# A change to a kernel

A Trainium2 kernel in raw Bass. Each change is traced through the code before it is run; then its result is given, and at the end why.

## The inputs

From the reference program:

~~~python
D_MODEL = 1024
BATCH = 1
SEQ = 1024
DEPTH = 1
MEM_LEN = 256
NORM_EPS = 1e-5
D_FF = 2816
SSD_WIDTH = D_MODEL // 2
DIFF_WIDTH = D_MODEL - SSD_WIDTH
SSD_HEAD_DIM = 64
SSD_HEADS = SSD_WIDTH // SSD_HEAD_DIM
SSD_GROUPS = 2
SSD_STATE = 128
SSD_CONV = 5
SSD_CHUNK = 128
SSD_CONV_DIM = SSD_WIDTH + 2 * SSD_GROUPS * SSD_STATE
DIFF_HEADS = 4
DIFF_HEAD_DIM = DIFF_WIDTH // (2 * DIFF_HEADS)
DIFF_V_DIM = 2 * DIFF_HEAD_DIM
ROPE_THETA = 500000.0
ROPE_DIM = DIFF_HEAD_DIM // 4
Q_BLOCK = 128
XATTN_HEADS = 4
XATTN_HEAD_DIM = D_MODEL // XATTN_HEADS
IN_SSD = SSD_WIDTH + SSD_CONV_DIM + 2 * SSD_HEADS
IN_DIFF = 3 * DIFF_WIDTH
D_IN_PROJ = IN_SSD + IN_DIFF
kernel_name = "hybrid_ssd_diffattn_macaron_encoder"
~~~

The reference program's inputs, by name, type and shape:

~~~text
x: float32 [1, 1024, 1024]
mem: float32 [1, 256, 1024]
ffn1_norm_g: float32 [1, 1024]
ffn1_w_gate: float32 [1, 1024, 2816]
ffn1_w_up: float32 [1, 1024, 2816]
ffn1_w_down: float32 [1, 2816, 1024]
mix_norm_g: float32 [1, 1024]
w_in: float32 [1, 1024, 3088]
conv_w: float32 [1, 5, 1024]
conv_b: float32 [1, 1024]
dt_bias_fwd: float32 [1, 8]
dt_bias_bwd: float32 [1, 8]
A_log_fwd: float32 [1, 8]
A_log_bwd: float32 [1, 8]
D_skip: float32 [1, 8]
ssd_norm_g: float32 [1, 512]
lambda_q1: float32 [1, 64]
lambda_k1: float32 [1, 64]
lambda_q2: float32 [1, 64]
lambda_k2: float32 [1, 64]
diff_subln_g: float32 [1, 128]
w_out: float32 [1, 1024, 1024]
xattn_norm_g: float32 [1, 1024]
mem_norm_g: float32 [1, 1024]
xattn_w_q: float32 [1, 1024, 1024]
xattn_w_kv: float32 [1, 1024, 2048]
xattn_w_o: float32 [1, 1024, 1024]
ffn2_norm_g: float32 [1, 1024]
ffn2_w_gate: float32 [1, 1024, 2816]
ffn2_w_up: float32 [1, 1024, 2816]
ffn2_w_down: float32 [1, 2816, 1024]
final_norm_g: float32 [1024]
~~~

## The kernel

This version passes the check below. Parts that the changes do not touch are left out, as marked.

~~~python
from contextlib import ExitStack
import concourse.bass as bass
import numpy as np
from concourse import mybir
F32 = mybir.dt.float32
F32R = mybir.dt.float32r
ACT = mybir.ActivationFunctionType
ALU = mybir.AluOpType
AX = mybir.AxisListType
P = 128
D = 1024
KT = D // P
S = 1024
HALF = 512
TC = S // P
# ... lines 16 to 19 left out
HD = 64
AH = 4
M = 256
LAMBDA_INIT = 0.8 - 0.6
# ... lines 24 to 30 left out
IDENT, ONES, TRIF, TRIB, ROPEP = (128 * i for i in range(5))
INV1024, INV256, INV128 = 640, 641, 642
NCST = 643
class Steps:
    def __init__(self, eng, sem):
        self.eng, self.sem, self.n = eng, sem, 0
    def mark(self, instruction):
        instruction.then_inc(self.sem, 1)
        self.n = self.n + 1
    def wait(self):
        self.eng.wait_ge(self.sem, self.n)
    def done(self, instruction):
        self.mark(instruction)
        self.wait()
def build(nc, xT, memT, par_d, cst_d, rope_d, wgu1, wd1, wgu2, wd2, w_in, w_dt, w_out, w_q, w_kv, w_o, out, dbg=None, stop=None):
# ... lines 46 to 53 left out
    X, _ = place("X", [P, KT, S], F32)
    XH, XH0 = place("XH", [P, KT, S], F32R)
    XL, XL0 = place("XL", [P, KT, S], F32R)
    RB, _ = place("RB", [P, S], F32)
# ... lines 58 to 67 left out
    hid_h, _ = place("hid_h", [P, 2, S], F32R)
    hid_l, _ = place("hid_l", [P, 2, S], F32R)
    T0 = at[0]
    tg, _ = place("tg", [P, 2, HALF], F32)
    tsl, _ = place("tsl", [P, 2, HALF], F32)
    tu, _ = place("tu", [P, 2, HALF], F32)
    ta, _ = place("ta", [P, 2, HALF], F32)
    assert at[0] <= nc.sbuf_usable_end, at[0]
    sq, _ = place("sq", [P, 2, S], F32, T0)
    ssum, _ = place("ssum", [P, S], F32, T0 + 2 * S * 4)
# ... lines 78 to 81 left out
    conv_acc, _ = place("conv_acc", [P, 2, S], F32, HOLE)
    rope, _ = place("rope", [P, 2, S], F32, HOLE)
    memX, _ = place("memX", [P, KT, M], F32, HOLE)
    Z0 = o_gl + 8192
    xbc, _ = place("xbc", [P, KT, S], F32, Z0)
    zy, _ = place("zy", [P, 4, S], F32, Z0 + 32768)
    vo, _ = place("vo", [P, 4, S], F32, Z0 + 49152)
    craw, _ = place("craw", [P, S + 8], F32, Z0 + 65536)
    o_small = Z0 + 65536 + 4 * (S + 8)
# ... lines 91 to 99 left out
    def inH(name, shape, dt_=F32):
        t, o = place(name, shape, dt_, H0[0])
        H0[0] = o + -(-int(np.prod(shape[1:])) * 4 // 32) * 32
        assert H0[0] <= XH0 + 65536, name
        return t
    stage = inH("stage", [P, 2, KT, P])
    a_c = inH("a_c", [P, 2, 16])
    xs_n = inH("xs_n", [P, 2, NH, HD])
    b_n = inH("b_n", [P, 2, 2, P])
    xdt = inH("xdt", [P, 2, 2, NH, HD])
    xw = inH("xw", [P, NH, HD])
    arg1 = inH("arg1", [P, NH, P])
    arg2 = inH("arg2", [P, NH, P])
    ecum = [inH("ecum0", [P, 2, NH, P]),
            place("ecum1", [P, 2, NH, P], F32, HOLE)[0]]
    cb = inH("cb", [P, 2, 2, P])
    carry = inH("carry", [P, 2, NH * HD])
    pbc = inH("pbc", [P, 2, NH * HD])
# ... lines 118 to 124 stand in the diff
    att = inH("att", [P, 2, S])
# ... lines 126 to 131 stand in the diff
    g_out, _ = place("g_out", [P, 16], F32, Z0 + 65536 + 1024)
    qx, _ = place("qx", [P, KT, S], F32, Z0)
    kv, _ = place("kv", [P, 16, M], F32, Z0 + 32768)
    mem_h, _ = place("mem_h", [P, KT, M], F32R, Z0 + 49152)
    mem_l, _ = place("mem_l", [P, KT, M], F32R, Z0 + 57344)
    RM, _ = place("RM", [P, M], F32, Z0 + 65536 + 2048)
    rm, _ = place("rm", [P, 3, 2], F32, Z0 + 65536 + 3072)
    H0[0] = XH0
    cq_h, cq_l = (inH(n, [P, 2, S], F32R) for n in ("cq_h", "cq_l"))
    ck_h, ck_l = (inH(n, [P, 2, M], F32R) for n in ("ck_h", "ck_l"))
    cv_c = inH("cv_c", [P, 2, M])
    cv_h, cv_l = (inH(n, [P, 2, M], F32R) for n in ("cv_h", "cv_l"))
    cp = inH("cp", [P, 4, M])
    cpT_h, cpT_l = (inH(n, [P, 2, S], F32R) for n in ("cpT_h", "cpT_l"))
    cst_ = inH("cstat", [P, 2, 8])
    gsq, _ = place("gsq", [P, KT, S], F32, Z0)
    sq_m, _ = place("sq_m", [P, 2, S], F32, Z0)
    ssum_m, _ = place("ssum_m", [P, S], F32, Z0 + 8192)
    msq, _ = place("msq", [P, KT, M], F32, XL0 + 16384)
    ident = cst[:, IDENT:IDENT + P]
# ... lines 152 to 154 left out
    x_spill = nc.dram_tensor("x_spill", (P, KT, S), F32, kind="Internal").ap()
    with ctx:
        PS = ctx.enter_context(nc.psum_tensor("PS", [P, 8, HALF], F32))
        sems = {}
        def sem(name):
            if name not in sems:
                sems[name] = ctx.enter_context(nc.semaphore(name))
            return sems[name]
        s_par, s_cst, s_x, s_wdt, s_rope, s_mem = (sem(n) for n in ("s_par", "s_cst", "s_x", "s_wdt", "s_rope", "s_mem"))
        s_gu = [sem(f"s_gu{i}") for i in range(2)]
        s_wd = [sem(f"s_wd{i}") for i in range(2)]
        s_wp = [sem(f"s_wp{i}") for i in range(2)]
        s_spill, s_out = sem("s_spill"), sem("s_out")
        s_back = [sem(f"s_back{i}") for i in range(4)]
        gu_hi, gu_lo, gu_used, wd_hi, wd_lo = (sem(n) for n in ("gu_hi", "gu_lo", "gu_used", "wd_hi", "wd_lo"))
        unit_done, unit_free, tg_done, silu_done, ta_done = (sem(n) for n in ("unit_done", "unit_free", "tg_done", "silu_done", "ta_done"))
        hid_hi, hid_lo, down_done = (sem(n) for n in ("hid_hi", "hid_lo", "down_done"))
        x_done, x_hi, x_lo = (sem(n) for n in ("x_done", "x_hi", "x_lo"))
        sq_done, sq_added = sem("sq_done"), sem("sq_added")
        rs_done, rs_inv, rn_done, rb_done, r_ready = (sem(n) for n in ("rs_done", "rs_inv", "rn_done", "rb_done", "r_ready"))
        wp_hi, wp_lo, blk_done, blk_free = (sem(n) for n in ("wp_hi", "wp_lo", "blk_done", "blk_free"))
        conv_done, conv_silu, swap_done, qk_ready = (sem(n) for n in ("conv_done", "conv_silu", "swap_done", "qk_ready"))
        wdt_done, dt_done, dt_out = (sem(n) for n in ("wdt_done", "dt_done", "dt_out"))
        sp_step, sp_act, cum_done = (sem(n) for n in ("sp_step", "sp_act", "cum_done"))
        stage_done, nat_tr, nat_done, xw_done, st_done, pb_done = (sem(n) for n in ("stage_done", "nat_tr", "nat_done", "xw_done", "st_done", "pb_done"))
        rows_done, arg_done, e_done, ecum_done, xdt_done, cdec_done = (sem(n) for n in ("rows_done", "arg_done", "e_done", "ecum_done", "xdt_done", "cdec_done"))
        cb_done, cb_used, m_done, y_done, y_out, carry_done = (sem(n) for n in ("cb_done", "cb_used", "m_done", "y_done", "y_out", "carry_done"))
# ... lines 182 to 189 stand in the diff
        msq_done, msum_done, mrow_done, minv_done, mroot_done, mspread_done, mr_done, mem_hi, mem_lo = (sem(n) for n in (
            "msq_done", "msum_done", "mrow_done", "minv_done", "mroot_done", "mspread_done", "mr_done", "mem_hi", "mem_lo"))
        c_hi, c_lo, cv_copied, cv_tr, cv_hi, cv_lo = (sem(n) for n in ("c_hi", "c_lo", "cv_copied", "cv_tr", "cv_hi", "cv_lo"))
        cs_done, cnm_done, cexp_done, cnorm_done, cp_tr, cp_hi, cp_lo, cpv_done, co_done = (sem(n) for n in (
            "cs_done", "cnm_done", "cexp_done", "cnorm_done", "cp_tr", "cp_hi", "cp_lo", "cpv_done", "co_done"))
        fin_done = sem("fin_done")
        dve_own, pool_own = sem("dve_own"), sem("pool_own")
        block = ctx.enter_context(nc.Block())
        def squares_of(n):
            return (sq_m, ssum_m) if n in (2, 3) else (sq, ssum)
        def chunk(c):
            return bass.ds(c * P, P) if not isinstance(c, int) else slice(c * P, (c + 1) * P)
        def one(j):
            return bass.ds(j, 1)
        @block.sync
        def _(sp):
            sp.dma_start(par[:], par_d).then_inc(s_par, 16)
            sp.dma_start(X[:], xT).then_inc(s_x, 16)
            sp.dma_start(cst[:], cst_d).then_inc(s_cst, 16)
            def ffn_loads(f, wgu, wd):
# ... lines 210 to 218 left out
                with sp.Fori(1, PAIRS) as i:
                    for c in range(2):
                        sp.wait_ge(gu_lo, i * 8 + (4 * (c0 + c - 1)))
                        sp.dma_start(wgu_raw[:, c], wgu[one(i * 2 + c)].rearrange("o p k w n -> (o p) k w n")).then_inc(s_gu[c], 16)
                        sp.wait_ge(wd_lo, i * 2 + (c0 + c - 1))
                        sp.dma_start(wd_raw[:, c], wd[one(i * 2 + c)].rearrange("o p n -> (o p) n")).then_inc(s_wd[c], 16)
            def projection_loads(w, b0, b1):
                with sp.Fori(0, (b1 - b0) // 2) as i:
                    for j in range(2):
                        sp.wait_ge(wp_lo, i * 2 + (b0 + j - 1))
                        sp.dma_start(wp_raw[:, j], w[one(i * 2 + j)].rearrange("o p k n -> (o p) k n")).then_inc(s_wp[j], 16)
# ... lines 230 to 235 left out
            sp.dma_start(x_spill, X[:]).then_inc(s_spill, 16)
            def w_in_loads(i0, i1):
                with sp.Fori(i0, i1) as i:
                    for j in range(2):
                        sp.wait_ge(wp_lo, i * 2 + (j - 1))
                        sp.dma_start(wp_raw[:, j], w_in[one(i * 2 + j)].rearrange("o p k n -> (o p) k n")).then_inc(s_wp[j], 16)
# ... lines 242 to 246 left out
            if stop == "ffn1":
                sp.wait_ge(x_done, XB[1])
                sp.dma_start(dbg, X[:]).then_inc(s_out, 16)
# ... lines 250 to 252 left out
                sp.wait_ge(conv_silu, 12)
                sp.dma_start(dbg, xbc[:]).then_inc(s_out, 16)
                sp.wait_ge(s_out, 16)
            if stop == "qk":
                sp.wait_ge(qk_ready, 8)
                sp.dma_start(dbg, X[:]).then_inc(s_out, 16)
                sp.wait_ge(s_out, 16)
            if stop == "yssd":
                sp.wait_ge(y_out, TC)
# ... lines 262 to 275 stand in the diff
            projection_loads(w_kv, B_KV, B_Q)
            projection_loads(w_q, B_Q, B_O)
            projection_loads(w_o, B_O, B_END)
            if stop in ("mix", "kv", "q", "co", "xattn"):
                if stop == "mix":
                    sp.wait_ge(x_done, XB[2])
                    sp.dma_start(dbg, X[:]).then_inc(s_out, 16)
                if stop == "xattn":
                    sp.wait_ge(x_done, XB[3])
                    sp.dma_start(dbg, X[:]).then_inc(s_out, 16)
# ... lines 286 to 288 left out
            for k in range(KT):
                sp.wait_ge(fin_done, k + 1)
                sp.dma_start(out[:, k], X[:, k]).then_inc(s_out, 16)
            sp.wait_ge(s_out, 16 * KT)
        @block.scalar
        def _(act):
            def split_weights(i, b, gain, src, hook=None):
# ... lines 296 to 302 left out
                for k in range(KT):
                    last = nc.scalar.activation(wp_h[:, b % 2, k], wp_raw[:, b % 2, k], ACT.Copy, scale=src[:, gain + k:gain + k + 1])
                last.then_inc(wp_hi, 1)
            def split_x(e, n, x_ready, both=True):
                sq_, _ = squares_of(n)
                def high(k):
                    x_ready(k)
                    nc.scalar.activation(XH[:, k], X[:, k], ACT.Copy).then_inc(x_hi, 1)
                def square(k):
                    if k >= 2 or n > 0:
                        act.wait_ge(sq_added, KT * n + k - 1)
                    nc.scalar.activation(sq_[:, k % 2], X[:, k], ACT.Square).then_inc(sq_done, 1)
# ... lines 315 to 329 left out
            def ffn(f, n, gain, before, after):
                c0, u0 = f * FC, 2 * f * FC
                def split_gu(i, c, pieces=range(4), first=False):
                    act.wait_ge(s_gu[c % 2], (i + c // 2) * 16 + 16 * (PAIRS * f + 1))
                    for q in pieces:
# ... lines 335 to 339 left out
                        for k in range(2 * q, 2 * q + 2):
                            last = nc.scalar.activation(wgu_h[:, k], wgu_raw[:, c % 2, k], ACT.Copy,
                                                        scale=par[:, gain + k:gain + k + 1])
                        last.then_inc(gu_hi, 1)
                def split_wd(i, c, first=False):
# ... lines 345 to 347 left out
                    nc.scalar.activation(wd_h[:, c], wd_raw[:, c], ACT.Copy).then_inc(wd_hi, 1)
                def unit(i, u):
# ... lines 350 to 352 left out
                    nc.scalar.activation(hid_h[:, u // 2, u % 2 * HALF:(u % 2 + 1) * HALF], ta[:, u % 2],
                                         ACT.Copy).then_inc(hid_hi, 1)
# ... lines 355 to 394 left out
            def conv_block(i, b, dst, j):
                if b < B_Z:
                    act.wait_ge(conv_done, i * 2 + b + 1)
                    nc.scalar.activation(dst[:, one(i * 2 + j)], conv_acc[:, b % 2:b % 2 + 1], ACT.Silu,
                                         bias=par[:, one(i * 2 + (CONVB + j))]).then_inc(conv_silu, 1)
                else:
                    act.wait_ge(blk_free, i * 2 + b + 1)
                    nc.scalar.activation(dst[:, one(i * 2 + j)], conv_acc[:, b % 2:b % 2 + 1], ACT.Silu).then_inc(conv_silu, 1)
            with act.Fori(0, (B_Z - B_XBC) // 2) as i:
                for j in range(2):
                    if j == 0:
                        act.wait_ge(s_wp[1], i * 16 + 16)
                        act.wait_ge(blk_done, i * 2)
                        for k in range(KT):
                            last = nc.scalar.activation(wp_h[:, 1, k], wp_raw[:, 1, k], ACT.Copy, scale=par[:, G_MIX + k:G_MIX + k + 1])
# ... lines 410 to 432 left out
            def natural(w, p):
                nc.scalar.activation(xs_n[:, p], PS[:, 4].rearrange("p (h d) -> p h d", h=NH), ACT.Copy)
                nc.scalar.activation(b_n[:, p], PS[:, 5, 0:2 * P].rearrange("p (g n) -> p g n", g=2), ACT.Copy).then_inc(w, 1)
# ... lines 436 to 440 left out
            def front(i, c):
# ... lines 442 to 451 left out
                nc.scalar.activation(pbc[:, c % 2:c % 2 + 1], prev_b[:, one(i * 2 + c)], ACT.Copy)
# ... lines 453 to 460 left out
            with act.Fori(0, TC // 2 - 1) as i:
                for c in range(2):
                    front(i, c + 1)
                    back(i, c)
            front(0, TC - 1)
            back(0, TC - 2)
            back(0, TC - 1)
            if stop == "yssd":
                return
# ... lines 470 to 481 stand in the diff
                            act.wait_ge(nm_done, h * 16 + (2 * s + t + 1))
# ... lines 483 to 501 stand in the diff
            nc.scalar.activation(rg[:, 2], rg[:, 1], ACT.Sqrt).then_inc(groot_done, 1)
            act.wait_ge(g_done, 1)
            split_weights(0, B_OUT, 0, g_out)
            for k in range(KT):
                act.wait_ge(gs_free, k + 1)
                src = zy[:, k] if k < 4 else vo[:, k - 4]
                nc.scalar.activation(XH[:, k], src, ACT.Copy).then_inc(x_hi, 1)
            act.wait_ge(s_mem, 16)
            act.wait_ge(x_lo, 3 * KT)
            nc.scalar.activation(mem_h[:], memX[:], ACT.Copy).then_inc(mem_hi, 1)
# ... lines 512 to 514 left out
            def square_loop(n, b0, b1, gain, src):
                def square(i, j):
                    act.wait_ge(x_done, i * 2 + (XB[n] - KT + j + 1))
                    act.wait_ge(sq_added, i * 2 + (KT * n + j - 1))
                    nc.scalar.activation(sq_m[:, j:j + 1], X[:, one(i * 2 + j)], ACT.Square).then_inc(sq_done, 1)
# ... lines 520 to 529 left out
            for k in range(KT):
                if k == 0:
                    act.wait_ge(blk_done, B_KV)
                nc.scalar.activation(XH[:, k], X[:, k], ACT.Copy).then_inc(x_hi, 1)
# ... lines 534 to 545 left out
            with act.Fori(0, AH) as h:
                act.wait_ge(cpv_done, h * 4)
                nc.scalar.activation(cq_h[:], qx[:, bass.ds(h * 2, 2)], ACT.Copy).then_inc(c_hi, 1)
                nc.scalar.activation(ck_h[:], kv[:, bass.ds(h * 2, 2)], ACT.Copy).then_inc(c_hi, 1)
                act.wait_ge(cv_tr, h + 1)
                nc.scalar.activation(cv_h[:], PS[:, 4].rearrange("p (m e) -> p m e", m=2), ACT.Copy).then_inc(cv_hi, 1)
                for s in range(TC + 1):
# ... lines 553 to 557 left out
                    if s >= 1:
                        q = s - 1
                        act.wait_ge(cp_tr, h * TC + (q + 1))
                        nc.scalar.activation(cpT_h[:, :, q * P:(q + 1) * P], PS[:, 2 + q % 2, 0:M].rearrange("p (m q) -> p m q", m=2),
                                             ACT.Copy).then_inc(cp_hi, 1)
            split_weights(0, B_O, 8, g_out)
            for k in range(KT):
                if k == 0:
                    act.wait_ge(cpv_done, 4 * AH)
                act.wait_ge(co_done, 4 * (k // 2 + 1))
                nc.scalar.activation(XH[:, k], qx[:, k], ACT.Copy).then_inc(x_hi, 1)
# ... lines 569 to 571 left out
            def to_ffn2():
                for k in range(KT):
# ... lines 574 to 576 left out
                    nc.scalar.activation(XH[:, k], X[:, k], ACT.Copy).then_inc(x_hi, 1)
            def to_end():
                for k in range(KT):
                    act.wait_ge(x_done, XB[4] - KT + k + 1)
                    act.wait_ge(sq_added, KT * 4 + k - 1)
                    nc.scalar.activation(sq[:, k % 2], X[:, k], ACT.Square).then_inc(sq_done, 1)
# ... lines 583 to 585 left out
        def _(pool):
            own = Steps(pool, pool_own)
            def sum_squares(n):
                sq_, ssum_ = squares_of(n)
                for k in range(KT):
# ... lines 591 to 595 left out
                    else:
                        last = nc.gpsimd.tensor_tensor(ssum_[:], ssum_[:], sq_[:, k % 2], ALU.add)
# ... lines 598 to 653 left out
            with pool.Fori(0, AH) as h:
                pool.wait_ge(v_tr, h)
                pool.tensor_copy(v_c[:], vo[:, one(h)].rearrange("p o s -> p (o s)")).then_inc(vc_done, 1)
            if stop == "att":
                return
            for g in range(2):
                pool.wait_ge(gsq_done, 2 * g + 2)
                pool.tensor_tensor(gsq[:, 2 * g], gsq[:, 2 * g], gsq[:, 2 * g + 1], ALU.add).then_inc(gsum_done, 1)
# ... lines 662 to 664 left out
            pool.tensor_tensor(qx[:, 4, 0:M], qx[:, 4, 0:M], qx[:, 4, M:2 * M], ALU.add).then_inc(msum_done, 1)
# ... lines 666 to 677 left out
        def _(pe):
# ... lines 679 to 780 left out
            for t in range(TC):
                for k in range(KT):
                    last = nc.tensor.matmul(PS[:, 7, 16 * t:16 * t + 16], X[:, k, t * P:(t + 1) * P], w_dtg[:, k], start=k == 0, stop=k == KT - 1)
# ... lines 784 to 787 left out
            def swap(i, b):
                pe.wait_ge(blk_free, i * 2 + (b + 1))
                pe.wait_ge(qk_ready, i * 2 + (b - B_QK - 1)) if (b - B_QK >= 2 or not isinstance(i, int)) else pe.wait_ge(dt_out, 1)
                for half in range(2):
                    last = nc.tensor.matmul(PS[:, 4 + 2 * (b % 2) + half], cst[:, ROPEP:ROPEP + P],
                                            X[:, one(i * 2 + (b - B_QK)), half * HALF:(half + 1) * HALF].rearrange("p o s -> p (o s)"), start=True, stop=True)
# ... lines 794 to 811 left out
            def transposes(p, w):
                for k in range(4):
                    nc.tensor.transpose(PS[:, 4, k * P:(k + 1) * P], stage[:, p, k], ident)
                for g in range(2):
                    last = nc.tensor.transpose(PS[:, 5, g * P:(g + 1) * P], stage[:, p, 4 + g], ident)
# ... lines 817 to 848 left out
            def back(i, c, first=False):
# ... lines 850 to 860 left out
                for h in range(NH):
                    r, col, hc = h % 2 * HD, h // 2 * P, slice(h * HD, (h + 1) * HD)
                    o = PS[r:r + HD, 7, col:col + P]
# ... lines 864 to 878 left out
            pe.wait_ge(y_out, TC)
            pe.wait_ge(ecum_done, TC)
            with pe.Fori(0, AH) as h:
                pe.wait_ge(vc_done, h + 1)
                pe.wait_ge(at_lo, h * TC)
                for k in range(KT):
                    last = nc.tensor.transpose(PS[:, 4 + k // 4, k % 4 * P:(k % 4 + 1) * P], v_c[:, k * P:(k + 1) * P], ident)
                last.then_inc(v_tr, 1)
                def scores(s):
# ... lines 888 to 931 stand in the diff
                else:
                    pe.wait_ge(gsq_done, 3 + g)
                src, inv = (gsq[:, 2 * g], INV256) if g < 2 else (gsq[:, 2 + g], INV128)
                for t in range(TC):
                    last = nc.tensor.matmul(PS[:, 6, 8 * g + t:8 * g + t + 1], src[:, t * P:(t + 1) * P], cst[:, inv:inv + 1], start=True, stop=True)
            last.then_inc(grow_done, 1)
            pe.wait_ge(groot_done, 1)
            for g in range(6):
                if g >= 2:
                    pe.wait_ge(gs_free, (2, 4, 5, 6)[g - 2])
                for t in range(TC):
                    last = nc.tensor.matmul(PS[:, 2 * (g % 2) + t // 4, t % 4 * P:(t % 4 + 1) * P],
                                            rg[:, 2, 8 * g + t:8 * g + t + 1].to_broadcast([P, P]), ident, start=True, stop=True)
# ... lines 945 to 957 left out
            for t in range(2):
                last = nc.tensor.matmul(PS[:, 7, t * P:(t + 1) * P], rm[:, 2, t:t + 1].to_broadcast([P, P]), ident, start=True, stop=True)
# ... lines 960 to 976 left out
            with pe.Fori(0, AH) as h:
                pe.wait_ge(cv_copied, h + 1)
                for m in range(2):
                    for e in range(2):
                        last = nc.tensor.transpose(PS[:, 4, m * M + e * P:m * M + (e + 1) * P], cv_c[:, e, m * P:(m + 1) * P], ident)
                last.then_inc(cv_tr, 1)
                def scores(s):
                    pe.wait_ge(cexp_done, h * TC + max(s - 1, 0))
                    o, qs = PS[:, s % 2, 0:M], slice(s * P, (s + 1) * P)
                    for k in range(2):
                        nc.tensor.matmul(o, cq_h[:, k, qs], ck_h[:, k], start=k == 0, stop=False)
                        nc.tensor.matmul(o, cq_h[:, k, qs], ck_l[:, k], start=False, stop=False)
                        last = nc.tensor.matmul(o, cq_l[:, k, qs], ck_h[:, k], start=False, stop=k == 1)
                    last.then_inc(cs_done, 1)
                def turn(s):
                    pe.wait_ge(cnorm_done, h * TC + (s + 1))
                    pe.wait_ge(cp_lo, h * TC + max(s - 1, 0))
                    for m in range(2):
                        last = nc.tensor.transpose(PS[:, 2 + s % 2, m * P:(m + 1) * P], cp[:, s % 4, m * P:(m + 1) * P], ident)
                    last.then_inc(cp_tr, 1)
                pe.wait_ge(c_lo, h * 2 + 2)
                for s in range(TC):
                    scores(s)
                    if s >= 1:
                        turn(s - 1)
                turn(TC - 1)
                pe.wait_ge(cv_lo, h + 1)
                for half in range(2):
                    pe.wait_ge(cp_lo, h * TC + (4 * half + 4))
                    for e in range(2):
                        pe.wait_ge(co_done, h * 4 + (e + 1) * half)
                        o, tok = PS[:, 6 + e], slice(half * HALF, (half + 1) * HALF)
                        for m in range(2):
                            ev = slice(e * P, (e + 1) * P)
# ... lines 1011 to 1014 left out
            pe.wait_ge(co_done, 4 * AH)
# ... lines 1016 to 1028 left out
        def _(dve):
            own = Steps(dve, dve_own)
            def low_x(e, k, src=None):
                dve.wait_ge(x_hi, KT * e + k + 1)
                nc.vector.tensor_tensor(XL[:, k], X[:, k] if src is None else src, XH[:, k].bitcast(F32), ALU.subtract).then_inc(x_lo, 1)
            def root(n):
                dve.wait_ge(rs_done, n + 1)
                own.done(nc.vector.tensor_scalar(rn[:, 0, 0:TC], PS[:, 6, 0:TC], EPS, None, ALU.add))
# ... lines 1037 to 1040 left out
            def ffn(f, n, gain, before, after):
# ... lines 1042 to 1050 left out
                def split_wd(i, c):
                    dve.wait_ge(wd_hi, i * 2 + (c0 + c + 1))
                    nc.vector.tensor_tensor(wd_l[:, c], wd_raw[:, c], wd_h[:, c].bitcast(F32),
                                            ALU.subtract).then_inc(wd_lo, 1)
                def unit(i, u):
# ... lines 1056 to 1063 left out
                    nc.vector.tensor_tensor(hid_l[:, u // 2, tok], ta[:, u % 2], hid_h[:, u // 2, tok].bitcast(F32),
                                            ALU.subtract).then_inc(hid_lo, 1)
                def add_down(i, m):
                    dve.wait_ge(down_done, i * KT + (KT * PAIRS * f + m + 1))
                    b = 4 + 2 * (m % 2)
                    nc.vector.scalar_tensor_tensor(out=X[:, m], in0=PS[:, b:b + 2].rearrange("p a b -> p (a b)"), scalar=0.5, in1=X[:, m],
                                                   op0=ALU.mult, op1=ALU.add).then_inc(x_done, 1)
# ... lines 1071 to 1122 left out
            def conv_block(i, j):
                dve.wait_ge(blk_done, i * 2 + j + 1)
                own_blk = i * 2 + j + 1
                nc.vector.tensor_tensor(craw[:, 2:S + 2], banks(j), RB[:], ALU.mult).then_inc(blk_free, 1)
# ... lines 1127 to 1150 left out
            dve.tensor_tensor(dt_raw[:], dt_raw[:], par[:, DTBIAS:DTBIAS + 16].unsqueeze(1).to_broadcast([P, TC, 16]),
                              ALU.add).then_inc(dt_out, 1)
# ... lines 1153 to 1158 left out
            with dve.Fori(0, (B_QK - B_V) // 2) as i:
                for j in range(2):
                    split_weights(i, B_V + j + 1, G_MIX, par)
                    dve.wait_ge(blk_done, i * 2 + (B_V + j + 1))
                    nc.vector.tensor_tensor(vo[:, one(i * 2 + j)].rearrange("p o s -> p (o s)"), banks(j), RB[:], ALU.mult).then_inc(blk_free, 1)
            def turn_qk(i, j, nstep):
# ... lines 1165 to 1171 left out
                nc.vector.tensor_tensor(xq, xq, t, ALU.add).then_inc(qk_ready, 1)
            def out_qk(i, j):
                dve.wait_ge(blk_done, i * 2 + (B_QK + j + 1))
                nc.vector.tensor_tensor(X[:, one(i * 2 + j)].rearrange("p o s -> p (o s)"), banks(j), RB[:], ALU.mult).then_inc(blk_free, 1)
# ... lines 1176 to 1197 left out
            dve.tensor_scalar(t1[:], ex[:], 1.0, None, ALU.add).then_inc(sp_step, 1)
            dve.wait_ge(sp_step, 2)
            own.done(nc.vector.tensor_scalar(dt_tmp[:], t1[:], 1.0, None, ALU.subtract))
            own.done(nc.vector.tensor_scalar(dt[:], dt_tmp[:], 0.0, None, ALU.is_equal))
            own.done(nc.vector.tensor_tensor(dt_tmp[:], dt_tmp[:], dt[:], ALU.add))
            dve.wait_ge(sp_act, 2)
            own.done(nc.vector.tensor_tensor(t2[:], t2[:], dt[:], ALU.add))
            own.done(nc.vector.reciprocal(dt_tmp[:], dt_tmp[:]))
            own.done(nc.vector.tensor_tensor(t2[:], t2[:], dt_tmp[:], ALU.mult))
            own.done(nc.vector.tensor_tensor(t2[:], t2[:], ex[:], ALU.mult))
            own.done(nc.vector.tensor_scalar(dt_raw[:], dt_raw[:], 0.0, None, ALU.max))
            own.done(nc.vector.tensor_tensor(dt[:], dt_raw[:], t2[:], ALU.add))
            dve.wait_ge(sp_act, 3)
            own.done(nc.vector.tensor_scalar(rn[:, 1, :], rn[:, 0, :], -1.0, None, ALU.mult))
            dve.tensor_tensor(da[:], dt[:], rn[:, 1, :].unsqueeze(1).to_broadcast([P, TC, 16]), ALU.mult).then_inc(dt_out, 1)
            dve.wait_ge(cum_done, 1)
            own.done(dve.tensor_copy(cum[:], PS[:, 7, 0:P].rearrange("p (c h) -> p c h", c=TC)))
            dve.tensor_tensor(dt_tmp[:], PS[:, 6, 0:P].rearrange("p (c h) -> p c h", c=TC), cum[:], ALU.subtract).then_inc(sp_step, 1)
# ... lines 1216 to 1220 left out
            def per_head(t, c, d, n):
                return t[:, one(c), 8 * d:8 * d + 8].rearrange("p o h -> p (o h)").unsqueeze(2).to_broadcast([P, NH, n])
# ... lines 1223 to 1225 left out
            with dve.Fori(0, TC - 1) as r:
# ... lines 1227 to 1229 left out
                dst = prev_b[:, one(c - 1)].rearrange("p o (h d) -> p (o h) d", h=NH)
                own.done(dve.tensor_tensor(dst, prev_b[:, one(c)].rearrange("p o (h d) -> p (o h) d", h=NH), per_head(etot, c, 1, HD), ALU.mult))
                dve.wait_ge(st_done, r + 1)
                dve.tensor_tensor(dst, dst, heads(PS[:, 6]), ALU.add).then_inc(pb_done, 1)
            own.n = base + TC - 1
            def first_part(i, c, nstep):
# ... lines 1236 to 1240 left out
                for d, a in enumerate((arg1, arg2)):
                    own.mark(dve.tensor_tensor(a[:], PS[:, 2 * d:2 * d + 2].rearrange("p a (h l) -> p (a h) l", l=P), per_head(cum, cc, d, P), ALU.subtract))
                own.wait()
                own.done(dve.tensor_scalar(arg2[:], arg2[:], 0.0, None, ALU.min))
                dve.scalar_tensor_tensor(out=arg1[:].rearrange("p h l -> p (h l)"), in0=arg1[:].rearrange("p h l -> p (h l)"), scalar=0.0,
                                         in1=arg2[:].rearrange("p h l -> p (h l)"), op0=ALU.min, op1=ALU.add).then_inc(arg_done, 1)
# ... lines 1247 to 1251 left out
            def second_part(i, c):
# ... lines 1253 to 1255 left out
                own.done(dve.tensor_tensor(m4, e4, cb[:, 1].unsqueeze(2).to_broadcast([P, 2, 4, P]), ALU.mult))
                dve.tensor_tensor(e4, e4, cb[:, 0].unsqueeze(2).to_broadcast([P, 2, 4, P]), ALU.mult).then_inc(m_done, 1)
            def third_part(i, c):
                p, cc = c % 2, i * 2 + c
                dve.wait_ge(y_done, i * 2 + (c + 1))
                for k in range(4):
                    ins = dve.scalar_tensor_tensor(out=tmps[:, k], in0=stage[:, p, k], scalar=par[:, DSKIP + k:DSKIP + k + 1],
                                                   in1=PS[:, 7, k * P:(k + 1) * P], op0=ALU.mult, op1=ALU.add)
                own.done(ins)
                dve.tensor_tensor(zy[:, :, chunk(cc)], zy[:, :, chunk(cc)], tmps[:], ALU.mult).then_inc(y_out, 1)
                dve.wait_ge(st2_done, i * 2 + (c + 1))
                own.done(dve.tensor_tensor(heads(carry[:, 1 - p]), heads(carry[:, p]), per_head(etot, cc, 0, HD), ALU.mult))
                dve.tensor_tensor(carry[:, 1 - p], carry[:, 1 - p], PS[:, 6], ALU.add).then_inc(carry_done, 1)
                dve.wait_ge(carry_done, i * 2 + (c + 1))
            base = own.n
            with dve.Fori(0, TC // 2) as i:
                for c in range(2):
                    first_part(i, c, i * 12 + (base + 6 * c))
                    second_part(i, c)
                    third_part(i, c)
            own.n = base + 6 * TC
            if stop == "yssd":
                return
            dve.wait_ge(y_out, TC)
            lv = par[:, LAM:LAM + 4 * HD].rearrange("p (a b d) -> p a b d", a=2, b=2)
# ... lines 1281 to 1298 stand in the diff
                    for t in range(2):
                        dve.wait_ge(sc_done, h * 16 + (2 * s + t + 1))
                        own.done(dve.tensor_reduce(stat[:, s % 2, t, 0:1], PS[:, 2 * t:2 * t + 2].rearrange("p a b -> p (a b)"), AX.X, ALU.max))
                        dve.tensor_scalar(stat[:, s % 2, 2 + t, 0:1], stat[:, s % 2, t, 0:1], -0.125, None, ALU.mult).then_inc(nm_done, 1)
                def combine(s):
# ... lines 1304 to 1333 stand in the diff
            dve.wait_ge(grow_done, 1)
            own.done(dve.tensor_scalar(rg[:, 0], PS[:, 6, 0:48], EPS, None, ALU.add))
            dve.reciprocal(rg[:, 1], rg[:, 0]).then_inc(ginv_done, 1)
            split_weights(0, B_OUT, 0, g_out)
            for g in range(6):
                dve.wait_ge(gs_done, g + 1)
                r = PS[:, 2 * (g % 2):2 * (g % 2) + 2].rearrange("p a b -> p (a b)")
                tiles_ = [zy[:, 2 * g], zy[:, 2 * g + 1]] if g < 2 else [vo[:, g - 2]]
                k0 = 2 * g if g < 2 else 2 + g
                for n_, y in enumerate(tiles_):
                    dve.tensor_tensor(y, y, r, ALU.mult).then_inc(gs_free, 1)
                for n_, y in enumerate(tiles_):
                    low_x(2, k0 + n_, y)
            dve.wait_ge(mem_hi, 1)
            dve.tensor_tensor(mem_l[:], memX[:], mem_h[:].bitcast(F32), ALU.subtract).then_inc(mem_lo, 1)
            dve.wait_ge(mrow_done, 1)
            own.done(dve.tensor_scalar(rm[:, 0], PS[:, 6, 0:2], EPS, None, ALU.add))
            dve.reciprocal(rm[:, 1], rm[:, 0]).then_inc(minv_done, 1)
            def residual(n, b0, b1, gain, src):
                def add(i, j):
                    dve.wait_ge(blk_done, i * 2 + (b0 + j + 1))
                    x = X[:, one(i * 2 + j)].rearrange("p o s -> p (o s)")
                    dve.tensor_tensor(x, banks(j), x, ALU.add).then_inc(x_done, 1)
                with dve.Fori(0, (b1 - b0) // 2 - 1) as i:
                    for j in range(2):
                        split_weights(i, b0 + j + 1, gain, src)
                        add(i, j)
                split_weights(0, b1 - 1, gain, src)
                add(KT // 2 - 1, 0)
                add(KT // 2 - 1, 1)
# ... lines 1364 to 1373 left out
            own.done(nc.vector.tensor_scalar(rn[:, 0, 0:TC], PS[:, 6, 0:TC], EPS, None, ALU.add))
            nc.vector.reciprocal(rn[:, 1, 0:TC], rn[:, 0, 0:TC]).then_inc(rs_inv, 1)
            def kv_out(i, j):
                dve.wait_ge(blk_done, i * 2 + (B_KV + j + 1))
                dve.tensor_tensor(kv[:, one(i * 2 + j)].rearrange("p o m -> p (o m)"), PS[:, 2 * j, 0:M], RM[:], ALU.mult).then_inc(blk_free, 1)
# ... lines 1379 to 1382 left out
            with dve.Fori(0, (B_Q - B_KV) // 2 - 1) as i:
# ... lines 1384 to 1387 left out
                dve.tensor_tensor(kv[:, one(i * 2 + 2)].rearrange("p o m -> p (o m)"), PS[:, 0, 0:M], RM[:], ALU.mult).then_inc(blk_free, 1)
# ... lines 1389 to 1393 left out
            def q_out(i, j):
                dve.wait_ge(blk_done, i * 2 + (B_Q + j + 1))
                dve.tensor_tensor(qx[:, one(i * 2 + j)].rearrange("p o s -> p (o s)"), banks(j), RB[:], ALU.mult).then_inc(blk_free, 1)
# ... lines 1397 to 1405 left out
            with dve.Fori(0, AH) as h:
                own.n = h * (2 * TC) + base
                dve.wait_ge(c_hi, h * 2 + 1)
                dve.tensor_tensor(cq_l[:], qx[:, bass.ds(h * 2, 2)], cq_h[:].bitcast(F32), ALU.subtract).then_inc(c_lo, 1)
                dve.wait_ge(c_hi, h * 2 + 2)
                dve.tensor_tensor(ck_l[:], kv[:, bass.ds(h * 2, 2)], ck_h[:].bitcast(F32), ALU.subtract).then_inc(c_lo, 1)
                dve.wait_ge(cv_hi, h + 1)
                dve.tensor_tensor(cv_l[:], PS[:, 4].rearrange("p (m e) -> p m e", m=2), cv_h[:].bitcast(F32), ALU.subtract).then_inc(cv_lo, 1)
                def largest(s):
                    dve.wait_ge(cs_done, h * TC + (s + 1))
                    own.done(dve.tensor_reduce(cst_[:, 0, s:s + 1], PS[:, s % 2, 0:M], AX.X, ALU.max))
                    dve.tensor_scalar(cst_[:, 0, s:s + 1], cst_[:, 0, s:s + 1], -0.0625, None, ALU.mult).then_inc(cnm_done, 1)
                def normalise(s):
                    dve.wait_ge(cexp_done, h * TC + (s + 1))
                    own.done(dve.reciprocal(cst_[:, 1, s:s + 1], cst_[:, 1, s:s + 1]))
                    dve.tensor_scalar(cp[:, s % 4], cp[:, s % 4], cst_[:, 1, s:s + 1], None, ALU.mult).then_inc(cnorm_done, 1)
                def low(s):
                    dve.wait_ge(cp_hi, h * TC + (s + 1))
                    sl = slice(s * P, (s + 1) * P)
                    dve.tensor_tensor(cpT_l[:, :, sl], PS[:, 2 + s % 2, 0:M].rearrange("p (m q) -> p m q", m=2), cpT_h[:, :, sl].bitcast(F32),
                                      ALU.subtract).then_inc(cp_lo, 1)
                for s in range(TC + 2):
# ... lines 1428 to 1431 left out
                    if s >= 2:
                        low(s - 2)
                for half in range(2):
                    for e in range(2):
                        dve.wait_ge(cpv_done, h * 4 + (2 * half + e + 1))
                        dve.tensor_scalar(qx[:, one(h * 2 + e), half * HALF:(half + 1) * HALF].rearrange("p o s -> p (o s)"), PS[:, 6 + e],
# ... lines 1438 to 1515 left out
~~~

## The check

Each version is built for the chip and then run in the instruction-level simulator with its race detector on. The run must end, and the outputs must be finite and agree with the reference within bounds. A version can fail by a data race, a semaphore race, a deadlock, NaN or inf, wrong values, a read of memory that it has not written, or a refusal by the build. The simulator fills memory that was never written with NaN and refuses most reads of bytes that still belong to an earlier tile.

## Change 1, to the kernel above

~~~diff
--- before.py
+++ after.py
@@ -118,7 +118,8 @@
     prev_b, _ = place("prev_b", [P, TC, NH * HD], F32, o_gh)
     tmps, _ = place("tmps", [P, 4, P], F32, Z0 + 65536)
     H0[0] = XH0
-    q_h, q_l, k_h, k_l = (inH(n, [P, S], F32R) for n in ("q_h", "q_l", "k_h", "k_l"))
+    q_h, q_l = (inH(n, [P, 2, S], F32R) for n in ("q_h", "q_l"))
+    k_h, k_l = (inH(n, [P, S], F32R) for n in ("k_h", "k_l"))
     v_c = inH("v_c", [P, S])
     v_h, v_l = (inH(n, [P, KT, P], F32R) for n in ("v_h", "v_l"))
     pr = inH("pr", [P, 2, 2, S])
@@ -126,6 +127,7 @@
     stat = inH("stat", [P, 2, 8, 2])
     lam = inH("lam", [P, 8])
     lam_t = inH("lam_t", [P, 2, HD])
+    diag = inH("diag", [P, 2, P])
     aT_h, o_ = place("aT_h", [P, KT, HALF], F32R, Z0)
     aT_l, _ = place("aT_l", [P, KT, HALF], F32R, Z0 + 16384)
     rg, _ = place("rg", [P, 3, 48], F32, Z0 + 65536)
@@ -182,8 +184,8 @@
         stage2, nat2_tr, nat2_done, xw2_done, st2_done = (sem(n) for n in ("stage2", "nat2_tr", "nat2_done", "xw2_done", "st2_done"))
         lam_sum, lam_exp = sem("lam_sum"), sem("lam_exp")
         qk_hi, qk_lo, vc_done, v_tr, v_hi, v_lo = (sem(n) for n in ("qk_hi", "qk_lo", "vc_done", "v_tr", "v_hi", "v_lo"))
-        sc_done, nm_done, exp_done, comb_done, at_tr, at_hi, at_lo, pv_done, o_done = (sem(n) for n in (
-            "sc_done", "nm_done", "exp_done", "comb_done", "at_tr", "at_hi", "at_lo", "pv_done", "o_done"))
+        sc_done, nm_done, exp_done, comb_done, diag_done, ratio_done, at_tr, at_hi, at_lo, pv_done, o_done = (sem(n) for n in (
+            "sc_done", "nm_done", "exp_done", "comb_done", "diag_done", "ratio_done", "at_tr", "at_hi", "at_lo", "pv_done", "o_done"))
         gsq_done, gsum_done, grow_done, ginv_done, groot_done, gs_done, gs_free = (sem(n) for n in (
             "gsq_done", "gsum_done", "grow_done", "ginv_done", "groot_done", "gs_done", "gs_free"))
         g_done = sem("g_done")
@@ -262,14 +264,14 @@
                 sp.dma_start(dbg[:, 0:4], zy[:]).then_inc(s_out, 16)
                 sp.wait_ge(s_out, 16)
             if stop == "att":
-                sp.wait_ge(o_done, 8)
+                sp.wait_ge(o_done, 16)
                 sp.dma_start(dbg[:, 0:4], vo[:]).then_inc(s_out, 16)
                 sp.wait_ge(s_out, 16)
             if stop in ("xbc", "qk", "yssd", "att"):
                 return
             sp.wait_ge(y_out, TC)
             sp.dma_start(memX[:], memT).then_inc(s_mem, 16)
-            sp.wait_ge(pv_done, 2 * AH)
+            sp.wait_ge(pv_done, 4 * AH)
             for q in range(4):
                 sp.dma_start(X[:, 2 * q:2 * q + 2], x_spill[:, 2 * q:2 * q + 2]).then_inc(s_back[q], 16)
             projection_loads(w_out, B_OUT, B_KV)
@@ -470,12 +472,15 @@
             act.wait_ge(lam_sum, 1)
             nc.scalar.activation(lam[:, 2:4], lam[:, 0:2], ACT.Exp).then_inc(lam_exp, 1)
             with act.Fori(0, AH) as h:
-                act.wait_ge(pv_done, h * 2)
-                nc.scalar.activation(q_h[:], X[:, one(h)].rearrange("p o s -> p (o s)"), ACT.Copy).then_inc(qk_hi, 1)
+                act.wait_ge(sc_done, h * 16)
+                for t in range(2):
+                    r = slice(t * HD, (t + 1) * HD)
+                    nc.scalar.activation(q_h[r, t], X[r, one(h)].rearrange("p o s -> p (o s)"), ACT.Copy).then_inc(qk_hi, 1)
                 nc.scalar.activation(k_h[:], X[:, one(h + AH)].rearrange("p o s -> p (o s)"), ACT.Copy).then_inc(qk_hi, 1)
+                act.wait_ge(pv_done, h * 4)
                 act.wait_ge(v_tr, h + 1)
                 nc.scalar.activation(v_h[:], PS[:, 4:6].rearrange("p a (k e) -> p (a k) e", e=P), ACT.Copy).then_inc(v_hi, 1)
-                for s in range(TC + 1):
+                for s in range(TC + 2):
                     if s < TC:
                         act.wait_ge(comb_done, h * TC + max(s - 1, 0))
                         for t in range(2):
@@ -483,19 +488,18 @@
                             nc.scalar.activation(pr[:, s % 2, t], PS[:, 2 * t:2 * t + 2].rearrange("p a b -> p (a b)"), ACT.Exp,
                                                  bias=stat[:, s % 2, 2 + t, 0:1], scale=0.125,
                                                  accum_out=stat[:, s % 2, 4 + t, 0:1]).then_inc(exp_done, 1)
-                    if s >= 1:
-                        q = s - 1
+                    if s >= 2:
+                        q = s - 2
                         act.wait_ge(at_tr, h * TC + (q + 1))
-                        if q % 4 == 0:
-                            act.wait_ge(pv_done, h * 2 + q // 4)
+                        act.wait_ge(pv_done, h * 4 + max(q // 2 - 1, 0))
                         nc.scalar.activation(aT_h[:, :, q % 4 * P:(q % 4 + 1) * P],
                                              PS[:, 4:6].rearrange("p a (k q) -> p (a k) q", q=P), ACT.Copy).then_inc(at_hi, 1)
             if stop == "att":
                 return
-            act.wait_ge(pv_done, 2 * AH)
+            act.wait_ge(pv_done, 4 * AH)
             for k in range(KT):
                 if k >= 4:
-                    act.wait_ge(o_done, 2 * (k - 3))
+                    act.wait_ge(o_done, 4 * (k - 3))
                 src = zy[:, k] if k < 4 else vo[:, k - 4]
                 nc.scalar.activation(gsq[:, k], src, ACT.Square).then_inc(gsq_done, 1)
             act.wait_ge(ginv_done, 1)
@@ -888,44 +892,44 @@
                     for t in range(2):
                         if s >= 1:
                             pe.wait_ge(exp_done, h * 16 + (2 * s + t - 1))
-                        r = slice(t * HD, (t + 1) * HD)
                         qs = slice(s * P, (s + 1) * P)
                         for half in range(2):
                             o, kk = PS[:, 2 * t + half], slice(half * HALF, (half + 1) * HALF)
-                            nc.tensor.matmul(o, q_h[r, qs], k_h[r, kk], start=True, stop=False)
-                            nc.tensor.matmul(o, q_h[r, qs], k_l[r, kk], start=False, stop=False)
-                            last = nc.tensor.matmul(o, q_l[r, qs], k_h[r, kk], start=False, stop=True)
+                            nc.tensor.matmul(o, q_h[:, t, qs], k_h[:, kk], start=True, stop=False)
+                            nc.tensor.matmul(o, q_h[:, t, qs], k_l[:, kk], start=False, stop=False)
+                            last = nc.tensor.matmul(o, q_l[:, t, qs], k_h[:, kk], start=False, stop=True)
                         last.then_inc(sc_done, 1)
                 def turn(s):
-                    pe.wait_ge(comb_done, h * TC + (s + 1))
+                    pe.wait_ge(diag_done, h * TC + (s + 1))
                     if s == 0:
                         pe.wait_ge(v_lo, h + 1)
                     else:
                         pe.wait_ge(at_lo, h * TC + s)
                     for k in range(KT):
-                        last = nc.tensor.transpose(PS[:, 4 + k // 4, k % 4 * P:(k % 4 + 1) * P], att[:, s % 2, k * P:(k + 1) * P], ident)
+                        last = nc.tensor.matmul(PS[:, 4 + k // 4, k % 4 * P:(k % 4 + 1) * P], att[:, s % 2, k * P:(k + 1) * P],
+                                                diag[:, s % 2], start=True, stop=True)
                     last.then_inc(at_tr, 1)
-                def values(qh):
-                    pe.wait_ge(at_lo, h * TC + (4 * qh + 4))
-                    pe.wait_ge(o_done, h * 2)
+                def values(j):
+                    pe.wait_ge(at_lo, h * TC + (2 * j + 2))
+                    pe.wait_ge(o_done, h * 4 + max(j - 1, 0))
+                    o, qs = PS[:, 6 + j % 2, 0:2 * P], slice(j % 2 * 2 * P, (j % 2 + 1) * 2 * P)
                     for k in range(KT):
-                        o = PS[:, 6 + qh]
-                        nc.tensor.matmul(o, v_h[:, k], aT_h[:, k], start=k == 0, stop=False)
-                        nc.tensor.matmul(o, v_h[:, k], aT_l[:, k], start=False, stop=False)
-                        last = nc.tensor.matmul(o, v_l[:, k], aT_h[:, k], start=False, stop=k == KT - 1)
+                        nc.tensor.matmul(o, v_h[:, k], aT_h[:, k, qs], start=k == 0, stop=False)
+                        nc.tensor.matmul(o, v_h[:, k], aT_l[:, k, qs], start=False, stop=False)
+                        last = nc.tensor.matmul(o, v_l[:, k], aT_h[:, k, qs], start=False, stop=k == KT - 1)
                     last.then_inc(pv_done, 1)
-                pe.wait_ge(qk_lo, h * 2 + 2)
-                for s in range(TC):
-                    scores(s)
-                    if s == 5:
-                        values(0)
-                    if s >= 1:
-                        turn(s - 1)
-                turn(TC - 1)
-                values(1)
+                pe.wait_ge(qk_lo, h * 3 + 3)
+                for s in range(TC + 3):
+                    if s < TC:
+                        scores(s)
+                    if s >= 4 and s % 2 == 0:
+                        values(s // 2 - 2)
+                    if 2 <= s <= TC + 1:
+                        turn(s - 2)
+                values(3)
             if stop == "att":
                 return
-            pe.wait_ge(o_done, 2 * AH)
+            pe.wait_ge(o_done, 4 * AH)
             for g in range(6):
                 if g < 2:
                     pe.wait_ge(gsum_done, g + 1)
@@ -1281,18 +1285,24 @@
             own.done(dve.tensor_tensor(lam_t[:], lv[:, :, 0], lv[:, :, 1], ALU.mult))
             dve.tensor_reduce(lam[:, 0:2], lam_t[:], AX.X, ALU.add).then_inc(lam_sum, 1)
             dve.wait_ge(lam_exp, 1)
-            own.done(dve.tensor_tensor(lam[:, 4:5], lam[:, 2:3], lam[:, 3:4], ALU.subtract))
-            own.done(dve.tensor_scalar(lam[:, 5:6], lam[:, 4:5], LAMBDA_INIT, None, ALU.add))
+            own.done(dve.tensor_tensor(lam[:, 4:5], lam[:, 3:4], lam[:, 2:3], ALU.subtract))
+            own.done(dve.tensor_scalar(lam[:, 5:6], lam[:, 4:5], LAMBDA_INIT, None, ALU.subtract))
+            for q_ in (q_h, q_l):
+                for t in range(2):
+                    dve.memset(q_[(1 - t) * HD:(2 - t) * HD, t].bitcast(F32), 0.0)
             dve.tensor_copy(g_out[:, 0:4], par[:, G_SSD:G_SSD + 4])
             dve.memset(g_out[:, 8:16], 1.0)
             dve.tensor_scalar(g_out[:, 4:8], par[:, G_SUB:G_SUB + 1].to_broadcast([P, 4]), 1.0 - LAMBDA_INIT, None, ALU.mult).then_inc(g_done, 1)
             base = own.n
-            PER_HEAD = 5 * TC
+            PER_HEAD = 3 * TC
             with dve.Fori(0, AH) as h:
                 own.n = h * PER_HEAD + base
-                for t, (hi, lo) in enumerate(((q_h, q_l), (k_h, k_l))):
-                    dve.wait_ge(qk_hi, h * 2 + (t + 1))
-                    dve.tensor_tensor(lo[:], X[:, one(h + AH * t)].rearrange("p o s -> p (o s)"), hi[:].bitcast(F32), ALU.subtract).then_inc(qk_lo, 1)
+                for t in range(2):
+                    r = slice(t * HD, (t + 1) * HD)
+                    dve.wait_ge(qk_hi, h * 3 + (t + 1))
+                    dve.tensor_tensor(q_l[r, t], X[r, one(h)].rearrange("p o s -> p (o s)"), q_h[r, t].bitcast(F32), ALU.subtract).then_inc(qk_lo, 1)
+                dve.wait_ge(qk_hi, h * 3 + 3)
+                dve.tensor_tensor(k_l[:], X[:, one(h + AH)].rearrange("p o s -> p (o s)"), k_h[:].bitcast(F32), ALU.subtract).then_inc(qk_lo, 1)
                 dve.wait_ge(v_hi, h + 1)
                 dve.tensor_tensor(v_l[:], PS[:, 4:6].rearrange("p a (k e) -> p (a k) e", e=P), v_h[:].bitcast(F32), ALU.subtract).then_inc(v_lo, 1)
                 def largest(s):
@@ -1304,30 +1314,31 @@
                     z = stat[:, s % 2]
                     dve.wait_ge(exp_done, h * 16 + (2 * s + 2))
                     own.done(dve.reciprocal(z[:, 6:8, 0:1], z[:, 4:6, 0:1]))
-                    own.done(dve.tensor_scalar(z[:, 7, 1:2], z[:, 7, 0:1], lam[:, 5:6], None, ALU.mult))
-                    own.done(dve.tensor_scalar(pr[:, s % 2, 1], pr[:, s % 2, 1], z[:, 7, 1:2], None, ALU.mult))
+                    dve.tensor_scalar(z[:, 7, 1:2], z[:, 7, 0:1], z[:, 4, 0:1], lam[:, 5:6], ALU.mult, ALU.mult).then_inc(ratio_done, 1)
                     dve.wait_ge(at_tr, h * TC + max(s - 1, 0))
-                    dve.scalar_tensor_tensor(out=att[:, s % 2], in0=pr[:, s % 2, 0], scalar=z[:, 6, 0:1], in1=pr[:, s % 2, 1],
-                                             op0=ALU.mult, op1=ALU.subtract).then_inc(comb_done, 1)
+                    dve.wait_ge(ratio_done, h * TC + (s + 1))
+                    dve.scalar_tensor_tensor(out=att[:, s % 2], in0=pr[:, s % 2, 1], scalar=z[:, 7, 1:2], in1=pr[:, s % 2, 0],
+                                             op0=ALU.mult, op1=ALU.add).then_inc(comb_done, 1)
+                    dve.tensor_scalar(diag[:, s % 2], ident, z[:, 6, 0:1], None, ALU.mult).then_inc(diag_done, 1)
                 def low(s):
                     dve.wait_ge(at_hi, h * TC + (s + 1))
                     sl = slice(s % 4 * P, (s % 4 + 1) * P)
                     dve.tensor_tensor(aT_l[:, :, sl], PS[:, 4:6].rearrange("p a (k q) -> p (a k) q", q=P), aT_h[:, :, sl].bitcast(F32),
                                       ALU.subtract).then_inc(at_lo, 1)
-                def values(qh):
-                    dve.wait_ge(pv_done, h * 2 + (qh + 1))
-                    dve.tensor_scalar(vo[:, one(h), qh * HALF:(qh + 1) * HALF].rearrange("p o s -> p (o s)"), PS[:, 6 + qh],
+                def values(j):
+                    dve.wait_ge(pv_done, h * 4 + (j + 1))
+                    dve.tensor_scalar(vo[:, one(h), j * 2 * P:(j + 1) * 2 * P].rearrange("p o s -> p (o s)"), PS[:, 6 + j % 2, 0:2 * P],
                                       1.0, None, ALU.mult).then_inc(o_done, 1)
-                for s in range(TC + 2):
+                for s in range(TC + 3):
+                    if s >= 3:
+                        low(s - 3)
                     if s < TC:
                         largest(s)
                     if 1 <= s <= TC:
                         combine(s - 1)
-                    if s >= 2:
-                        low(s - 2)
-                    if s == 6:
-                        values(0)
-                values(1)
+                    if s >= 5 and s % 2 == 1:
+                        values((s - 5) // 2)
+                values(3)
             own.n = base + PER_HEAD * AH
             if stop == "att":
                 return
~~~

### Trace

1. Hunks in order.
 - Placement: q_h and q_l become [P,2,S]; k_h and k_l stay [P,S].
 - `diag` [P,2,P] is new.
 - Semaphores `diag_done` and `ratio_done` are new.
 - SP waits: `o_done` 16, `pv_done` 4*AH.
 - ACT: q split by partition halves, qk_hi 3 per head, `sc_done` wait, aT one step later, pv_done waits in units of 4 per head.
 - PE: K=128 scores on zero-padded q, `turn` as a matmul with diag (banks 4-5), `values(j)` on 256 columns in bank 6 + j%2, new loop.
 - DVE: sign of lam, four memsets, PER_HEAD 3*TC, qk_lo 3 per head, new `combine`, `low` moved to s-3, `values(j)` four times.

2. Space. From XH0, bytes per partition: q 16384, k 8192 (24576), v_c 4096 (28672), v_h/v_l 8192 (36864), pr 16384 (53248), att 8192 (61440), stat 128, lam 32, lam_t 512 (62112), diag 1024 (63136). The assert in `inH` allows 65536, so 2400 bytes remain. It fits.

3. Zero padding. `dve.memset(q_[(1 - t) * HD:(2 - t) * HD, t].bitcast(F32), 0.0)` clears partitions 64-127 of slot 0 and 0-63 of slot 1. ACT and DVE write `q_h[r, t]` and `q_l[r, t]` on the other halves, so nothing ever overwrites the zeros. Could PE read before the memsets? It waits `qk_lo >= h*3+3`, whose increments come from later DVE instructions; the skill gives VectorE a strict FIFO. Could the memsets hit old stage, xs_n or b_n bytes still being read? DVE has already waited y_done, st2_done and carry_done through the last chunk. Whether the build objects to an F32 memset feeding an F32R matmul operand, the Trainium skill does not say.

4. q and k reuse across heads. ACT waits `sc_done >= h*16`; scores gives 2 per s, 16 per head, so all score reads of the previous head are over. DVE writes q_l and k_l after qk_hi 3h+1..3h+3, which follow that wait. Closed by that count.

5. Combine algebra. lam[4] = exp(l1) - exp(l0), lam[5] = that minus LAMBDA_INIT, which is -lambda. `z[:, 7, 1:2]` = (1/sum1)*sum0*(-lambda). att = pr1*z7 + pr0, and diag = ident/sum0. Then att.T @ diag scales each query column by 1/sum0, giving p0/sum0 - lambda*p1/sum1. This is right. Both pointer scalars are fp32. The reciprocal is waited by own.done, the ratio by ratio_done h*TC+s+1. own counts per s: two in `largest`, one in `combine`, so 3*TC agrees with PER_HEAD.

6. att and diag slots. combine(2) rewrites slot 0 after `at_tr >= h*TC+1`, so turn(0) has read both. diag is written after att on DVE, and `turn` waits diag_done, which also covers att. At s=0 of a new head, slot 0 was last read by turn(6) of the previous head, and at_tr h*TC covers it.

7. Progress in head 0, where TC = 8. PE s=2: scores(2), turn(0) on diag_done 1 (DVE s=1). ACT s=2: exp(2), then aT q=0 on at_tr 1. DVE s=3: low(0) on at_hi 1. PE s=3: turn(1) on at_lo 1. PE s=4: values(0) on at_lo 2, from DVE low(1), first in its s=4. ACT q=4 needs pv_done 1, given at PE s=4. DVE s=5: values(0) on pv_done 1. PE s=8: values(2) on at_lo 6, o_done 1. PE s=9: turn(7) on at_lo 7, which is low(6) at DVE s=9. DVE s=10: low(7). No cycle appears.

8. aT slots. q=4,5 reuse columns 0-255 after pv_done 1; q=6,7 reuse 256-511 after pv_done 2. `max(q // 2 - 1, 0)` gives 1,1,2,2. Correct, provided that pv_done counts exactly four per head. Does it?

9. The PE loop: `for s in range(TC + 3)` runs s = 0..10. `if s >= 4 and s % 2 == 0: values(s // 2 - 2)` fires at s=4 (j=0), s=6 (j=1), s=8 (j=2) and s=10 (10//2 - 2 = 3, j=3). After the loop stands `values(3)` again. PE therefore runs values(3) twice and pv_done rises by five per head. On DVE, `s >= 5 and s % 2 == 1` fires at 5, 7, 9 (j=0,1,2), and one `values(3)` follows: four. The two sides disagree.

10. Consequence in head 0. The first values(3), at s=10, writes `PS[:, 7, 0:256]` and raises pv_done to 4. The second waits at_lo 8 (met) and `o_done >= 0*4 + 2` (also met, since the first needed the same), so it starts at once and writes bank 7 with start=True. Meanwhile DVE's values(3) waits `pv_done >= 4` and reads `PS[:, 6 + 3 % 2, 0:2 * P]`, which is bank 7. Nothing orders that read with the second group's writes: PE waits for no o_done 4, and DVE does not wait for pv_done 5. The PSUM page names a TensorE write and a VectorE read in one bank and quadrant at once as a collision.

11. More from the same surplus. ACT in head 1 waits `pv_done >= 4` and v_tr 2, then rewrites v_h. The head 1 transposes follow the second values(3) in PE order, so v_tr covers that one. Head 1 begins with pv_done at 5, so DVE's values(3) of head 1, waiting for 8, may read bank 7 before its result exists. ACT's aT waits also come one early, and worse each head, though at_tr still covers those slots; DVE's early values(3) means wrong values and further races later.

12. Remaining consumers: SP `pv_done >= 16` is reached in head 3 (5*3 + 1), before the last values. X is then reloaded over q/k rows whose score reads are no longer protected by that count. This comes after the finding.

13. Weighing: build and space look fine, and no deadlock shows. The unordered second write of bank 7 against DVE's read is present on every schedule in head 0, and is met before the wrong counts of head 1. Forecast: the race detector reports a data race on PSUM bank 7, between the repeated values(3) matmuls and DVE's values(3) read. Wrong values would follow otherwise.

Verdict before the run: it fails with a data race (chance of passing: 3 in 100).

### Result

The version failed with a data race.

~~~text
PsumBankConflict: PSUM bank conflict (core 0): DVE READ(PS) and the earlier PE WRITE(PS) both use PSUM bank 7, partitions 0-31, and nothing orders them: the earlier instruction is PE instruction #5224 and engine DVE is only synchronized with PE instructions through #5219.
Prior Instruction I-4071 :  PE Matmult out=[dt.float32@PS_set+3584:[[4096, 128], [1, 256]]] in=[dt.float32r@aT_l_116_set+768:[[4096, 128], [1, 256]], dt.float32r@v_h_107_set+128:[[1024, 128], [1, 128]]] start_tensor_calc=False stop_tensor_calc=False tile_size=(128, 128) tile_position=(0, 0) 
Current Instruction I-7036 : DVE TensorScalarPtr out=[dt.float32@vo_78_set:R[DVE_tmp_7034][[4096, 128], [1, 256]]] in=[dt.float32@PS_set+3584:[[4096, 128], [1, 256]], 1] op0=AluOpType.mult reverse0=False op1=AluOpType.bypass reverse1=False apply_transpose=False is_tensor_scalar_addr=False is_scalar_tensor_tensor=False is_tensor_tensor_scan=False negate_second_output=False  update:S[o_done]++1
~~~

## Trying a fix

Steps 9 and 10 found this fault. Offset 3584 is 7 * 512, bank 7; I-4071 is a matmul of PE's second `values(3)`, and I-7036 is DVE's read. PE instruction #5224 lies beyond #5219, the last one DVE is synchronized with.

~~~diff
--- before.py
+++ after.py
@@ -927,5 +927,4 @@
                     if 2 <= s <= TC + 1:
                         turn(s - 2)
-                values(3)
             if stop == "att":
                 return
~~~

The PE loop still issues `values` for j = 0 to 3 at s = 4, 6, 8 and 10, so `pv_done` rises by four per head, as ACT, DVE and SP count it. DVE's own trailing `values(3)` stays, since its loop stops at j = 2. No wait or space changes. The remaining risk is a later fault that the early stop hid, in the head turnover or the left-out lines; the printed counts agree. Chance of passing: 90 in 100.

The patched version passed the check.

The pass confirms that four `values` groups per head suffice, and that the hunks pass together; none was tested alone, and the patched version was not run on a chip. The patch cures the fault and gives up no overlap or part of the change: the group at s = 10 remains. Ending the PE loop at `range(TC + 2)` and keeping the tail call would give the same order of groups.

## Why change 1 failed

The deciding rule is a count: a wait such as `pv_done >= h * 4 + 4` orders a read after the group counted, not after a surplus one. A surplus group that writes the same bank needs an order of its own with the read: it must wait for the read, or the read must wait for it too. Before the change, `values(0)` at s = 5 and the tail `values(1)` were the only calls, two against two.

A run on a chip could be harmed too: the PSUM page says a TensorE write and a VectorE read of one bank and quadrant at once raise PSUM_COLLISION and return wrong data.

The trace in hindsight. The forecast was right: steps 9 and 10 decided it, with the group count, the bank and the missing wait.

Step 12 is right about when `pv_done` reaches 16, but false where it speaks of "q/k rows whose score reads are no longer protected by that count". Scores read q_h, q_l, k_h and k_l, not X. X is read by the ACT copies and DVE subtractions, all over by `qk_lo` 12, which PE awaits before head 3's scores, ahead of the sixteenth `pv_done`.

The other faults of step 11 were not run; they come from the surplus, so the patched version lacks them. It keeps the F32 memsets, so its pass settles the doubt of step 3 about the build.

To carry over. When a pipelined loop is re-split into more, smaller groups, list the index of every trip together with any tail call left outside the loop, and check that the producer's increments per outer iteration equal the step by which the consumers' waits advance per iteration.
